# A change to a kernel

A Trainium2 kernel in raw Bass. Each change is traced through the code before it is run; then its result is given, and at the end why.

## The inputs

From the reference program:

~~~python
D_MODEL = 1024
BATCH = 1
SEQ = 512
DEPTH = 2
DEC_BATCH = 8
DEC_SEQ = 1
PAST_LEN = 2048
PAGE_SIZE = 128
N_A = DEPTH // 2
N_B = DEPTH - N_A
PLE_DIM = 256
EPS = 1e-6
GLA_HEADS = 4
GLA_DK = D_MODEL // 2
GLA_DV = D_MODEL
GLA_HK = GLA_DK // GLA_HEADS
GLA_HV = GLA_DV // GLA_HEADS
GATE_RANK = 16
GATE_NORM = 16.0
CHUNK = 64
GLA_IN = 2 * GLA_DK + 2 * GLA_DV + GATE_RANK
SB_HEADS = 16
SB_HD = D_MODEL // SB_HEADS
SB_WIDTH = SB_HEADS * SB_HD
Q_BLOCK = 128
SB_BIAS_INIT = -8.0
kernel_name = 'yoco_gla_stickbreaking_step'
_drawn_inputs = setup_inputs
def setup_inputs(seed: int = 0) -> dict:
    key = jax.random.key(seed)
    ks = jax.random.split(key, 24)
    n_pages = PAST_LEN // PAGE_SIZE
    n_pool = (DEC_BATCH * n_pages * 5) // 4
    def nrm(k, shape, scale=1.0):
        return jax.random.normal(k, shape, jnp.float32) * scale
    perm = jax.random.permutation(ks[5], n_pool)[:DEC_BATCH * n_pages]
    page_table = perm.reshape(DEC_BATCH, n_pages).astype(jnp.int32)
    return {
        'x_prompt': nrm(ks[0], (BATCH, SEQ, D_MODEL)),
        'x_sample': nrm(ks[1], (DEC_BATCH, DEC_SEQ, D_MODEL)),
        'state_gla': nrm(ks[2], (N_A, DEC_BATCH, GLA_HEADS, GLA_HK, GLA_HV), 0.3),
        'cache_k': nrm(ks[3], (n_pool, PAGE_SIZE, SB_HEADS, SB_HD)),
        'cache_v': nrm(ks[4], (n_pool, PAGE_SIZE, SB_HEADS, SB_HD)),
        'page_table': page_table,
        'p_prompt': nrm(ks[6], (DEPTH, BATCH, SEQ, PLE_DIM)),
        'p_sample': nrm(ks[7], (DEPTH, DEC_BATCH, DEC_SEQ, PLE_DIM)),
        'g_pre': 1.0 + nrm(ks[8], (DEPTH, D_MODEL), 0.05),
        'w_ple_gate': nrm(ks[9], (DEPTH, D_MODEL, D_MODEL), D_MODEL ** -0.5),
        'w_ple_up': nrm(ks[10], (DEPTH, PLE_DIM, D_MODEL), 0.5 * PLE_DIM ** -0.5),
        'g_ple': 1.0 + nrm(ks[11], (DEPTH, D_MODEL), 0.05),
        'gla_w_in': nrm(ks[12], (N_A, D_MODEL, GLA_IN), D_MODEL ** -0.5),
        'gla_w_gk2': nrm(ks[13], (N_A, GATE_RANK, GLA_DK), GATE_RANK ** -0.5),
        'gla_b_gk': nrm(ks[14], (N_A, GLA_DK), 0.1),
        'gla_g_out': 1.0 + nrm(ks[15], (N_A, GLA_HV), 0.05),
        'gla_w_out': nrm(ks[16], (N_A, GLA_DV, D_MODEL), 0.5 * GLA_DV ** -0.5),
        'g_kv': 1.0 + nrm(ks[17], (D_MODEL,), 0.05),
        'w_kv': nrm(ks[18], (D_MODEL, 2 * SB_WIDTH), D_MODEL ** -0.5),
        'sb_w_in': nrm(ks[19], (N_B, D_MODEL, 2 * SB_WIDTH), D_MODEL ** -0.5),
        'sb_bias': SB_BIAS_INIT + nrm(ks[22], (N_B, SB_HEADS), 0.3),
        'sb_w_out': nrm(ks[20], (N_B, SB_WIDTH, D_MODEL), 0.5 * SB_WIDTH ** -0.5),
        'g_final': 1.0 + nrm(ks[21], (D_MODEL,), 0.05),
    }
def setup_inputs(seed=0):
    import zlib
    import numpy as np
    out = dict(_drawn_inputs(seed))
    spreads = {}
    factors = {'cache_k': 8.0,
     'cache_v': 7.744,
     'g_ple': 8.0,
     'gla_g_out': 4.168,
     'sb_w_in': 8.0,
     'sb_bias': 8.0,
     'sb_w_out': 7.562}
    for name, (base, spread) in spreads.items():
        noise = np.random.default_rng([zlib.crc32(name.encode()), seed]).standard_normal(out[name].shape)
        drawn = base * np.exp(spread * noise) if base else spread * noise
        out[name] = __import__('jax').numpy.asarray(drawn.astype(out[name].dtype))
    for name, factor in factors.items():
        out[name] = (out[name] * factor).astype(out[name].dtype)
    return out
~~~

## The kernel

This version passes the check below. Parts that the changes do not touch are left out, as marked.

~~~python
import concourse.bass as bass
from concourse import mybir
from contextlib import ExitStack
F32 = mybir.dt.float32
F32R = mybir.dt.float32r
BF16 = mybir.dt.bfloat16
I32 = mybir.dt.int32
ALU = mybir.AluOpType
ACT = mybir.ActivationFunctionType
AX = mybir.AxisListType
P = 128
D = 1024
KT = D // P
NP_TOK = 512
NS = 8
# ... lines 16 to 25 left out
SH, HD = 16, 64
NPG = 16
PAST = P * NPG
NPAGES = NS * NPG
# ... lines 30 to 48 left out
S_BLOCKS = [(name, k) for name, n in S_STAGES for k in range(n)]
S_FIRST = {name: sum(n for _, n in S_STAGES[:i]) for i, (name, _) in enumerate(S_STAGES)}
S_DONE = {name: S_FIRST[name] + n for name, n in S_STAGES}
S_BANK = {"qk": 2, "v": 6, "g": 2, "wo": 5, "up": 6, "ple": 7, "q1": 5}
S_WIDE = S_FIRST["q1"]
NSB = len(S_BLOCKS)
# ... lines 55 to 59 left out
PAGES_THROUGH = {}
_n = 0
for _j in range(PHASES["g1"][0]):
    _n = min(NPAGES, _n + PAGES_AT.get(_j, 0))
    PAGES_THROUGH[_j] = _n
assert _n == NPAGES
FEW = PAGES_THROUGH[PHASES["up0"][0] - 1]
SLOT_OF = [i % 8 if i < S_WIDE else (i - S_WIDE) % 4 for i in range(NSB)]
SLOT_OF += [n % 4 if n < FEW else (4, 5, 6, 0, 1, 2, 3)[(n - FEW) % 7] for n in range(2 * NPAGES)]
SLOT_TURN, SLOT_LAST = [], []
for _e, _s in enumerate(SLOT_OF):
    _before = [i for i in range(_e) if SLOT_OF[i] == _s]
    SLOT_TURN.append(len(_before) + 1)
    SLOT_LAST.append(_before[-1] if _before else None)
QUAD = 4
PAIR_BUF, PAIR_TURN = {}, {}
for _p in range(1, NJOBS // 2):
    _first = PHASES[UNSPLIT[0]][0] // 2
    _native = _first <= _p < PHASES["K"][0] // 2
    PAIR_BUF[_p] = (_p - _first) % 4 if _native else _p % 2
    PAIR_TURN[_p] = sum(b == PAIR_BUF[_p] for b in PAIR_BUF.values())
ZW = NPG * P + SH
ZB = {0: (0, 0), 2: (0, P), 1: (1, 0), 3: (2, 0)}
PSEG = {0: 0, 2: 128, 1: 512, 3: 768}
SEG = {0: 0, 2: 129, 1: 514, 3: 771}
NZ = P * (1 + 2 + 3 + 4)
AB = {0: (3, 0), 1: (4, 0), 3: (4, 384), 2: (1, 256)}
AO = {0: 0, 1: 512, 3: 896, 2: 1024}
def phase_of(job):
    for name, (j0, n, m0) in PHASES.items():
        if j0 <= job < j0 + n:
            return name
    raise ValueError(job)
def tiles_through(job):
    if job < PHASES["q"][0]:
        return 1
    name = phase_of(job)
    j0, _, m0 = PHASES[name]
    return m0 + (job - j0 + 1) * (4 if name[:2] == "up" else 1)
def wide(job):
    return phase_of(job) in WITH_SAMPLES
def unsplit(job):
    return phase_of(job) in UNSPLIT
def splits_through(job):
    return sum(not unsplit(j) for j in range(job + 1))
def pages_at(job):
    return range(PAGES_THROUGH.get(job - 1, 0), PAGES_THROUGH.get(job, NPAGES))
def on_pool(n):
# ... lines 108 to 113 stand in the diff
    return 2 + next(j for j, n in PAGES_THROUGH.items() if n >= (b - 1) * NPG)
QUADS = NPAGES // QUAD
PER_SAMPLE = NPG // QUAD
class Steps:
    def __init__(self, engine, sem):
        self.engine, self.sem, self.n = engine, sem, 0
    def did(self, ins):
        self.n += 1
        ins.then_inc(self.sem, 1)
    def wait(self):
        self.engine.wait_ge(self.sem, self.n)
    def then(self, ins):
        self.did(ins)
        self.wait()
def build(nc, x_prompt, x_sample, state_gla, cache_k, cache_v, page_table, p_prompt, p_sample,
          g_pre, w_ple_gate, w_ple_up, g_ple, gla_w_in, gla_w_gk2, gla_b_gk, gla_g_out, gla_w_out,
          g_kv, w_kv, sb_w_in, sb_bias, sb_w_out, g_final,
          y_prompt, y_sample, st_prompt, st_sample, k_prompt, v_prompt, k_sample, v_sample):
    with ExitStack() as ctx:
        top = [(nc.sbuf_base + 63) // 64 * 64]
        def at(name, shape, dt, offset):
            return nc.alloc_sbuf_tensor_at(name, shape, dt, offset=offset)
        def size(shape, dt=F32):
            n = 2 if dt == BF16 else 4
            for s in shape[1:]:
                n *= s
            return (n + 63) // 64 * 64
        def new(name, shape, dt=F32):
            t = at(name, shape, dt, top[0])
            top[0] += size(shape, dt)
            assert top[0] <= nc.sbuf_usable_end, (name, top[0] - nc.sbuf_usable_end)
            return t
        hT = new("hT", [P, KT, T])
        off_raw = top[0]
        w_raw = new("w_raw", [P, 2, 2048])
        off_split = top[0]
        w_hi = [new(f"w_hi{i}", [P, 1024], F32R) for i in range(2)]
        w_lo = [new(f"w_lo{i}", [P, 1024], F32R) for i in range(2)]
        off_work = top[0]
        work = new("work", [P, 4, T])
        sqacc = new("sqacc", [P, T])
# ... lines 155 to 162 left out
        biasbc = new("biasbc", [P, SH])
        nbiasbc = new("nbiasbc", [P, SH])
        biascol = new("biascol", [P, 1])
        nbiascol = new("nbiascol", [P, 1])
        ptab = new("ptab", [1, NPAGES], I32)
# ... lines 168 to 172 left out
        slot = [new(f"slot{i}", [P, D]) for i in range(4)]
        off_zq = top[0]
        zs = new("zs", [P, ZW])
        zall = at("zall", [P, NPG, P], F32, off_zq)
# ... lines 177 to 240 left out
        slot += [at(f"slot{4 + i}", [P, D], F32, off_slots + (1 + i) % 4 * D * 4) for i in range(4)]
# ... lines 242 to 255 left out
        pp = [ctx.enter_context(nc.psum_tensor(f"pp{i}", [P, 2, 512], F32)) for i in range(4)]
# ... lines 257 to 262 left out
        def S(name):
            if name not in sems:
                sems[name] = ctx.enter_context(nc.semaphore(name))
            return sems[name]
# ... lines 267 to 286 left out
                    w_hi[j % 2][:].rearrange("p (k n) -> p k n", k=k),
                    w_lo[j % 2][:].rearrange("p (k n) -> p k n", k=k))
        def tokens_of(x_set):
            return T if x_set >= 3 else NP_TOK
        def x_parts(n):
            hi, lo = (xa_hi, xa_lo) if X_SETS[n // KT] == "A" else (xb_hi, xb_lo)
            t = tokens_of(n // KT)
            return hi[:, n % KT, 0:t], lo[:, n % KT, 0:t]
        def x_order(n):
            return X_SPLIT.index(n // KT) * KT + n % KT
        def x_whole(n):
            return xn[n // KT][:, n % KT, 0:tokens_of(n // KT)]
        def x_gain(n):
            g0 = X_GAIN[n // KT]
            if g0 is None:
                return None
            c = g0 + (n % 2 if g0 == GOUT else n % KT)
            return gcol[:, c:c + 1]
        def last_tile(name):
            j0, n, _ = PHASES[name]
            return tiles_through(j0 + n - 1)
        def halves(ap):
            return ap.rearrange("p (t n) -> p t n", t=2)
        def by_feature(ap):
            return ap.rearrange("p (v g t) -> p v g t", v=SV, g=GH)
        assert max(map(query_job, range(NS))) < PHASES["g1"][0]
        @block.sync
        def _(sp):
            for r0, n, v in ((0, 16, g_pre), (16, 16, g_ple), (32, 8, g_kv), (GFINAL, 8, g_final),
                             (GOUT, 2, gla_g_out), (BGK, 4, gla_b_gk)):
                flat = v if len(v.shape) == 1 else v.rearrange("a b -> (a b)")
                sp.dma_start(vrows[r0:r0 + n, :], flat.rearrange("(r c) -> r c", c=P)).then_inc(S("vec_in"), 16)
            sp.dma_start(biasrow[0:1, 0:SH], sb_bias).then_inc(S("bias_in"), 16)
            sp.wait_ge(S("s_zero"), 2)
            for g in range(GH):
                sp.dma_start(xs[SW * g:SW * g + NS, :], x_sample[:, 0, g * HV:(g + 1) * HV]).then_inc(S("xs_in"), 16)
            sp.dma_start(psS[0:NS, :], p_sample[0, :, 0, :]).then_inc(S("xs_in"), 16)
            def slot_free(e):
                before = SLOT_LAST[e]
                if before is None:
                    return
# ... lines 328 to 334 stand in the diff
                name, k = S_BLOCKS[i]
                w, c0 = {"qk": (gla_w_in[0], 0), "v": (gla_w_in[0], 1024), "g": (gla_w_in[0], 2048), "wo": (gla_w_out[0], 0),
                         "up": (w_ple_up[0], 0), "ple": (w_ple_gate[0], 0), "q1": (sb_w_in[0], 0)}[name]
                slot_free(i)
                sp.dma_start(slot[SLOT_OF[i]][:], w[k * P:(k + 1) * P, c0:c0 + D]).then_inc(S(f"slot_in{SLOT_OF[i]}"), 16)
            for i in range(S_FIRST["g"]):
                load_block(i)
                if i == 1:
                    sp.dma_start(w2[:, :], gla_w_gk2[0]).then_inc(S("w2_in"), 16)
                    sp.dma_start(ptab[0:1, :], page_table.rearrange("b n -> (b n)").rearrange("(o n) -> o n", o=1)).then_inc(S("ptab_in"), 16)
            sp.wait_ge(S("gcol_t"), 1)
            sp.dma_start(s0[:, :, :], state_gla[0].rearrange("b h k v -> k (b h) v")).then_inc(S("s0_in"), 16)
            for i in range(S_FIRST["g"], NSB):
                load_block(i)
            def load_page(n):
                idx = sp.value_load(ptab[0:1, n % NPAGES:n % NPAGES + 1], min_val=0, max_val=cache_k.shape[0] - 1)
                slot_free(NSB + n)
                s = SLOT_OF[NSB + n]
                src = cache_k if n < NPAGES else cache_v
                sp.dma_start(slot[s][:], src[bass.ds(idx, 1)].rearrange("o t h d -> (o t) (h d)")).then_inc(S(f"slot_in{s}"), 16)
            sp.wait_ge(S("ptab_in"), 16)
            for n in range(2 * NPAGES):
                if n == FEW:
                    sp.wait_ge(S("o_mm"), GH)
                    sp.wait_ge(S("st_out"), 16 * GH)
                load_page(n)
            sp.wait_ge(S("z_p"), SH)
            sp.dma_start(pin1[:, :, :], p_prompt[1, 0].rearrange("(b p) d -> p b d", p=P)).then_inc(S("p1_in"), 16)
            sp.dma_start(ps1[:, :], p_sample[1, :, 0, :]).then_inc(S("p1_in"), 16)
            for k in range(KT):
                sp.wait_ge(S("y_out"), k + 1)
                sp.dma_start(y_prompt[0].rearrange("(b p) d -> p b d", p=P)[:, :, k * P:(k + 1) * P],
                             ystage[:, :, k * P:(k + 1) * P]).then_inc(S("results"), 16)
            sp.dma_start(y_sample[:, 0, :], ysrow[:, :]).then_inc(S("results"), 16)
            sp.wait_ge(S("results"), 16 * (KT + 1))
            sp.wait_ge(S("st_out"), 16 * GH)
            sp.wait_ge(S("ss_out"), 16)
            sp.wait_ge(S("kv_ss"), 16 * 4)
            for e in range(4):
                sp.wait_ge(S(f"k_st{e}"), 16 * KT // 4)
            sp.wait_ge(S("v_st"), 16)
        @block.gpsimd
        def _(pool):
# ... lines 378 to 419 left out
            def multiply_pages(job):
                for n in pages_at(job):
                    if on_pool(n):
                        s = SLOT_OF[NSB + n]
                        pool.wait_ge(S("qb_in"), n // NPG + 1)
                        pool.wait_ge(S(f"slot_in{s}"), 16 * SLOT_TURN[NSB + n])
                        nc.gpsimd.tensor_tensor(slot[s][:], slot[s][:], qb[:, (n // NPG) % 2, :],
                                                ALU.mult).then_inc(S("k_mul_pool"), 1)
# ... lines 428 to 432 left out
            nc.gpsimd.memset(zs[:, NPG * P:ZW], 0.0).then_inc(S("zs_pad"), 1)
            pool.wait_ge(S("a_t"), 4)
            own.then(nc.gpsimd.memset(bmask, 0.0))
            part = bmask.rearrange("p (h d) -> p h d", d=HD)
            own.then(nc.gpsimd.affine_select(out=part, in_=part, compare_op=ALU.not_equal, fill=1.0, base=0,
                                             pattern=[[1, SH], [0, HD]], channel_multiplier=-1))
            own.then(nc.gpsimd.affine_select(out=part, in_=part, compare_op=ALU.not_equal, fill=1.0, base=32,
                                             pattern=[[1, SH], [0, HD]], channel_multiplier=-1))
            own.then(nc.gpsimd.affine_select(out=part, in_=part, compare_op=ALU.not_equal, fill=1.0, base=64,
                                             pattern=[[1, SH], [0, HD]], channel_multiplier=-1))
            nc.gpsimd.affine_select(out=part, in_=part, compare_op=ALU.not_equal, fill=1.0, base=96,
                                    pattern=[[1, SH], [0, HD]], channel_multiplier=-1).then_inc(S("bmask"), 1)
# ... lines 445 to 447 left out
        def _(act):
# ... lines 449 to 479 left out
            def x_hi(n, src):
# ... lines 481 to 484 left out
                else:
                    nc.scalar.activation(dst, src, ACT.Copy, scale=g).then_inc(S("x_hi"), 1)
# ... lines 487 to 504 left out
            def s_square(i, src):
                nc.scalar.activation(sgS[:], src, ACT.Square, accum_out=ssq[:, i:i + 1]).then_inc(S("s_sq"), 1)
# ... lines 507 to 518 left out
            nc.scalar.copy(biasbc[:], sC[:, 416:416 + SH])
            nc.scalar.activation(nbiasbc[:], sC[:, 416:416 + SH], ACT.Copy, scale=-1.0)
            nc.scalar.copy(biascol[:], sC[:, 432:433])
            nc.scalar.activation(nbiascol[:], sC[:, 432:433], ACT.Copy, scale=-1.0).then_inc(S("bias_out"), 1)
            for k in range(KT):
                act.wait_ge(S("x_T"), k + 1)
                x_hi(k, hT[:, k, 0:NP_TOK])
                square(k, hT[:, k, 0:NP_TOK])
            split_hi(0)
            split_hi(1)
            rms(0)
            split_hi(2)
            act.wait_ge(S("s_dz"), 1)
            own.then(nc.scalar.activation(deS[:], dzS[:], ACT.Abs))
            own.then(nc.scalar.activation(deS[:], deS[:], ACT.Exp, scale=-1.0))
            nc.scalar.activation(deS[:], deS[:], ACT.Ln, bias=1.0).then_inc(S("s_ln"), 1)
            split_hi(3)
            act.wait_ge(S("s_dz"), 2)
            nc.scalar.activation(deS[:], dzS[:], ACT.Exp, scale=1 / GATE_NORM).then_inc(S("s_dec"), 1)
            for j in range(4, 8):
                split_hi(j)
            act.wait_ge(S("s_used"), S_DONE["g"])
            act.wait_ge(S("s_rstd"), 1)
            nc.scalar.activation(sgS[:], sA["g"], ACT.Sigmoid, scale=srstd[:, 0:1]).then_inc(S("s_sig"), 1)
            act.wait_ge(S("s_new"), NS * GH)
            act.dma_start(st_sample[0].rearrange("b h k v -> k (b h) v"), s0[:, :, :]).then_inc(S("ss_out"), 16)
            act.wait_ge(S("s_o"), 1)
            act.wait_ge(S("s_gs"), 1)
            own.then(nc.scalar.activation(sgS[:], sB[:, HV:2 * HV], ACT.Square, accum_out=ssq[:, 1:2]))
            s_root(1, ssq[:, 1:2], HV)
            split_hi(8)
            split_hi(9)
            act.wait_ge(S("s_h"), 1)
            s_square(2, xs[:])
            act.wait_ge(S("s_fold"), 2)
            s_root(2, sC[:, 320:321], D)
            split_hi(10)
            act.wait_ge(S("s_used"), S_DONE["up"])
            nc.scalar.copy(upS[:], sA["up"]).then_inc(S("s_up"), 1)
            act.wait_ge(S("s_used"), S_DONE["ple"])
            act.wait_ge(S("s_rstd"), 3)
            nc.scalar.activation(sgS[:], sA["ple"], ACT.Sigmoid, scale=srstd[:, 2:3]).then_inc(S("s_sig"), 1)
            split_hi(11)
            act.wait_ge(S("s_h"), 2)
            s_square(3, xs[:])
            act.wait_ge(S("s_fold"), 3)
            s_root(3, sC[:, 320:321], D)
# ... lines 566 to 573 stand in the diff
                        query_out(b)
            def v_rows(u):
                act.wait_ge(S("v_t"), u + 1)
                if u == 0:
                    act.wait_ge(S("ss_out"), 16)
                nc.scalar.copy(vtok[:, :, u * P:(u + 1) * P], bank[4].rearrange("p (b n) -> p b n", b=TB)).then_inc(S("v_out"), 1)
            def decays_ln(h):
                if h == 0:
                    act.wait_ge(S("s_used"), S_WIDE)
                if h >= 2:
                    act.wait_ge(S("kdec"), h - 1)
                e = gE[h % 2]
                act.wait_ge(S("gk_out"), h + 1)
                own.then(nc.scalar.activation(e[:], gkT[:, h, :], ACT.Abs))
                own.then(nc.scalar.activation(e[:], e[:], ACT.Exp, scale=-1.0))
                nc.scalar.activation(e[:], e[:], ACT.Ln, bias=1.0).then_inc(S("gk_ln"), 1)
            def decays_exp(h):
                act.wait_ge(S("gk_d"), h + 1)
                if h == 0:
                    act.wait_ge(S("ss_out"), 16)
                nc.scalar.activation(dec[:, h, :], gkT[:, h, CH - 1:NP_TOK:CH], ACT.Exp, scale=1 / GATE_NORM)
                nc.scalar.activation(gE[h % 2][:], gkT[:, h, :], ACT.Exp, scale=1 / GATE_NORM)
                own.did(nc.scalar.activation(gD[h % 2][:], gD[h % 2][:], ACT.Exp, scale=1 / GATE_NORM))
                own.wait()
                nc.scalar.activation(gkT[:, h, :], gkT[:, h, :], ACT.Exp, scale=-1 / GATE_NORM).then_inc(S("gk_e"), 1)
            for u in range(1, 8):
                split_hi(PHASES["v"][0] + u + 1)
                v_rows(u - 1)
                if 2 <= u < 2 + GH:
                    decays_exp(u - 2)
                if 1 <= u <= GH:
                    decays_ln(u - 1)
                queries_at(PHASES["v"][0] + u)
            def o_copies(h):
                act.dma_start(st_prompt[0, 0, h], states[:, NCH - 1, :]).then_inc(S("st_out"), 16)
                act.wait_ge(S("o_mm"), h + 1)
                if h:
                    act.wait_ge(S("oss_mm"), h)
                nc.scalar.copy(qT[:, h, :], bank[6])
                nc.scalar.copy(kT[:, h, :], bank[7])
                nc.scalar.activation(work[:, 0, 0:NP_TOK], bank[6], ACT.Square)
                nc.scalar.activation(work[:, 1, 0:NP_TOK], bank[7], ACT.Square).then_inc(S("o_out"), 1)
# ... lines 616 to 619 left out
            for u in range(8):
                h = u // 2
                split_hi(PHASES["g"][0] + u + 1)
                if u == 0:
                    v_rows(7)
                if u >= 2:
                    act.wait_ge(S("silu"), u - 1)
                act.wait_ge(S("evac"), PHASES["g"][2] + u + 1)
                sigmoid_tile(u, gT[:, u, :], work[:, 2 + u % 2, 0:NP_TOK])
                if u % 2 == 0:
                    if h:
                        act.wait_ge(S("st_step"), h * NCH)
                        o_copies(h - 1)
                    act.wait_ge(S("kd_t"), h + 1)
                    nc.scalar.copy(kdtok[:, h % 2].rearrange("p b n -> p (b n)"), bank[4]).then_inc(S("kd_out"), 1)
                elif h:
                    o_rms(h - 1)
                queries_at(PHASES["g"][0] + u)
            act.wait_ge(S("mm"), last_tile("g"))
            act.dma_start(pin0[:, :, :], p_prompt[0, 0].rearrange("(b p) d -> p b d", p=P)).then_inc(S("p_in"), 16)
            act.wait_ge(S("st_step"), GH * NCH)
            o_copies(GH - 1)
            split_hi(PHASES["up0"][0] + 1)
            act.wait_ge(S("pt"), 1)
            nc.scalar.copy(pT_hi[:, 0, :], bank[5]).then_inc(S("pt_hi"), 1)
            o_rms(GH - 1)
            load_pair(PHASES["wo0"][0] // 2 + 1)
            act.wait_ge(S("pt"), 2)
            nc.scalar.copy(pT_hi[:, 1, :], bank[5]).then_inc(S("pt_hi"), 1)
            queries_at(PHASES["up0"][0])
            queries_at(PHASES["up0"][0] + 1)
            act.wait_ge(S("gated"), GH)
            for i in range(KT):
                x_hi(KT + i, gT[:, i, :])
            def loads_at(j):
                if j == PHASES["wo0"][0]:
                    load_pair(j // 2 + 2)
                if j % 2 == 0 and j // 2 + 3 <= PHASES["K"][0] // 2 + 1:
                    load_pair(j // 2 + 3)
            for u in range(8):
                j = PHASES["wo0"][0] + u
                loads_at(j)
# ... lines 662 to 667 stand in the diff
                loads_at(j)
                if u == 0:
                    rms(1)
                act.wait_ge(S("evac"), tiles_through(j))
                sigmoid_tile(8 + u, work[:, 2 + u % 2, 0:NP_TOK], work[:, 2 + u % 2, 0:NP_TOK])
# ... lines 673 to 684 stand in the diff
                dst = V1[:, :, u * P:(u + 1) * P]
                if t == 0:
                    act.wait_ge(S("a_s"), 1)
                if t >= 8:
                    act.wait_ge(S(f"k_st{u % 4}"), 32)
                act.wait_ge(S("kv_t"), t + 1)
                nc.scalar.copy(dst, bank[4].rearrange("p (b n) -> p b n", b=TB))
                if t % 4 == 0 and t:
                    act.wait_ge(S("kv_ss"), 16 * (t // 4))
                nc.scalar.copy(sqacc[0:NS, (t % 4) * P:(t % 4 + 1) * P], bank[5][0:NS, 0:P]).then_inc(S("kv_out"), 1)
                act.wait_ge(S("kv_out"), t + 1)
                if t < 8:
                    act.dma_start(k_prompt[0].rearrange("(b p) h d -> p b (h d)", p=P)[:, :, u * P:(u + 1) * P],
                                  dst).then_inc(S(f"k_st{u % 4}"), 16)
                if t % 4 == 3:
                    out = (k_sample if t < 8 else v_sample)[:, 0].rearrange("b h d -> b (h d)")
                    c0 = (u - 3) * P
                    act.dma_start(out[:, c0:c0 + 512], sqacc[0:NS, 0:512]).then_inc(S("kv_ss"), 16)
                if t == 15:
                    act.dma_start(v_prompt[0].rearrange("(b p) h d -> p b (h d)", p=P), V1[:, :, :]).then_inc(S("v_st"), 16)
            def sample_sigmoids(g):
                act.wait_ge(S("z_t"), g + 1)
                c = slice(g * 512, (g + 1) * 512)
                nc.scalar.activation(scum[:, c], bank[6 + g % 2], ACT.Sigmoid, bias=nbiascol[:], scale=-HD ** -0.5)
                nc.scalar.activation(ssig[:, c], bank[6 + g % 2], ACT.Sigmoid, bias=biascol[:],
                                     scale=HD ** -0.5).then_inc(S("s1_sig"), 1)
            def sample_weights_out(g):
                act.wait_ge(S("a_t"), g + 1)
                nc.scalar.copy(zs[:, g * 512:(g + 1) * 512], bank[6 + g % 2]).then_inc(S("zs_out"), 1)
            def head_sigmoids(h):
                act.wait_ge(S("z_p"), h + 1)
                if h >= 2:
                    act.wait_ge(S("at_t"), h - 1)
                for q in (0, 2, 1, 3):
                    bk, c0 = ZB[q]
                    n = (q + 1) * P
                    nc.scalar.activation(pcum[h % 2][:, SEG[q]:SEG[q] + n], bank[bk][:, c0:c0 + n], ACT.Sigmoid,
                                         bias=nbiasbc[:, h:h + 1], scale=-HD ** -0.5)
                for bk, c0, n in ((0, 0, 512), (1, 512, 256), (2, 768, 512)):
                    last = nc.scalar.activation(psig[h % 2][:, c0:c0 + n], bank[bk][:, 0:n], ACT.Sigmoid,
                                                bias=biasbc[:, h:h + 1], scale=HD ** -0.5)
                last.then_inc(S("sig_p"), 1)
            def head_weights(h):
                act.wait_ge(S("at_t"), h + 1)
                if h:
                    act.wait_ge(S("o_p"), h)
                for bk, b0, c0, n in ((3, 0, 0, 512), (4, 0, 512, 512), (1, 256, 1024, 256)):
                    last = nc.scalar.copy(pat[:, c0:c0 + n], bank[bk][:, b0:b0 + n])
                last.then_inc(S("at_out"), 1)
            for i in range(24):
# ... lines 735 to 740 stand in the diff
                    sigmoid_tile(16 + i, g1T[:, i, :], work[:, 2 + i % 2, :])
                    if i in (1, 2):
                        sample_sigmoids(2 * i - 2)
                        sample_sigmoids(2 * i - 1)
                    if i >= 4:
                        x_hi(4 * KT + 2 * i - 8, hT[:, 2 * i - 8, :])
                        x_hi(4 * KT + 2 * i - 7, hT[:, 2 * i - 7, :])
                    if i in (5, 6):
                        sample_weights_out(2 * i - 10)
                        sample_weights_out(2 * i - 9)
                if 7 <= i < 23:
                    split_hi(j + 1)
                if i >= KV_LAG + 8:
                    kv_tile(i - KV_LAG - 8)
            for t in range(16 - KV_LAG, 16):
                kv_tile(t)
            head_sigmoids(0)
            for h in range(SH):
                if h + 1 < SH:
                    head_sigmoids(h + 1)
                head_weights(h)
            for c in range(2):
                act.wait_ge(S("pt"), 3 + c)
                nc.scalar.copy(pT1_hi[:, c, 0:NP_TOK], bank[4 + c])
                nc.scalar.copy(pT1_hi[:, c, NP_TOK:T], bank[(3, 6)[c]][:, 0:NS]).then_inc(S("pt_hi"), 1)
            act.wait_ge(S("v_used"), NPAGES // QUAD)
            split_hi(PHASES["up1"][0])
            split_hi(PHASES["up1"][0] + 1)
            split_hi(PHASES["wo1"][0])
            act.wait_ge(S("so1_used"), NS)
            for i in range(KT):
                x_hi(5 * KT + i, g1T[:, i, :])
            for u in range(8):
                j = PHASES["wo1"][0] + u
                split_hi(j + 1)
                act.wait_ge(S("evac"), tiles_through(j))
                x_hi(6 * KT + u, hT[:, u, :])
                square(3 * KT + u, hT[:, u, :])
            for u in range(8):
                j = PHASES["ple1"][0] + u
                split_hi(j + 1)
# ... lines 782 to 793 left out
        def _(dve):
# ... lines 795 to 835 left out
            nc.vector.tensor_copy(biasrow[0:1, SH:P].rearrange("o (b h) -> o b h", h=SH),
                                  biasrow[0:1, 0:SH].unsqueeze(1).to_broadcast([1, NS - 1, SH])).then_inc(S("bias_row"), 1)
# ... lines 838 to 884 left out
                                                   bank[4 + h][:, b % 2 * HV:(b % 2 + 1) * HV], ALU.mult, ALU.add).then_inc(S("s_new"), 1)
            q_out(0)
            for h in range(GH):
                dve.wait_ge(S("gk_mm"), h + 1)
                nc.vector.tensor_scalar(gkT[:, h, :], bank[4 + h], gcol[:, BGK + h:BGK + h + 1], None, ALU.add).then_inc(S("gk_out"), 1)
            dve.wait_ge(S("s_dec"), 1)
            dve.wait_ge(S("s0_in"), 16)
            for h in range(GH):
                sample_states(2 * h)
                sample_states(2 * h + 1)
                split_lo(PHASES["q"][0] + h + 2)
                if h < GH - 1:
                    q_out(h + 1)
            dve.wait_ge(S("s_sig"), 1)
            nc.vector.scalar_tensor_tensor(gS[:], sA["g"], srstd[:, 0:1], sgS[:], ALU.mult, ALU.mult).then_inc(S("s_gs"), 1)
            normed(PHASES["k"][0], kT[:, 0, :])
            s_recip(1)
            nc.vector.scalar_tensor_tensor(ogS[:], sB[:, HV:2 * HV], srstd[:, 1:2], gS[:], ALU.mult, ALU.mult).then_inc(S("s_og"), 1)
            split_lo(8)
            normed(PHASES["k"][0] + 1, kT[:, 1, :])
            dve.wait_ge(S("s_t"), 3)
            s_stationary(hsB, GOUT)
            split_lo(9)
            dve.wait_ge(S("s_used"), S_DONE["wo"])
            nc.vector.tensor_tensor(xs[:], xs[:], sA["wo"], ALU.add).then_inc(S("s_h"), 1)
            normed(PHASES["k"][0] + 2, kT[:, 2, :])
            dve.wait_ge(S("s_t"), 4)
            s_stationary(hsA, 16)
            s_recip(2)
            split_lo(10)
            normed(PHASES["k"][0] + 3, kT[:, 3, :])
            dve.wait_ge(S("s_up"), 1)
            dve.wait_ge(S("s_sig"), 2)
            own.then(nc.vector.tensor_tensor(sgS[:], sgS[:], upS[:], ALU.mult))
            nc.vector.tensor_tensor(xs[:], xs[:], sgS[:], ALU.add).then_inc(S("s_h"), 1)
            split_lo(11)
            normed(PHASES["v"][0], work[:, 2, :])
            dve.wait_ge(S("s_t"), 5)
            s_stationary(hsB, 8)
            nc.vector.tensor_copy(hT[:, :, NP_TOK:T].rearrange("p (g v) t -> p v g t", v=SV),
                                  by_feature(sB[:, 0:HV])[:, :, :, 0:NS]).then_inc(S("s_h"), 1)
            s_recip(3)
# ... lines 927 to 932 stand in the diff
                    else:
                        dve.wait_ge(S("qb_in"), b + 1)
                        dve.wait_ge(S(f"slot_in{SLOT_OF[NSB + n]}"), 16 * SLOT_TURN[NSB + n])
                        own.then(nc.vector.tensor_tensor(at, at, qb[:, b % 2, :], ALU.mult))
                    nc.vector.tensor_reduce(zall[:, n % NPG, b * SH:(b + 1) * SH], at.rearrange("p (h d) -> p h d", d=HD),
                                            AX.X, ALU.add).then_inc(S("k_used"), 1)
            def decays_sum(h):
                g = gkT[:, h, :]
                dve.wait_ge(S("gk_ln"), h + 1)
                if h == 0:
                    dve.wait_ge(S("masks"), 1)
                own.then(nc.vector.scalar_tensor_tensor(g, g, 0.0, gE[h % 2][:], ALU.min, ALU.subtract))
                own.then(nc.vector.tensor_tensor_scan(g, chmask[:], g, 0.0, ALU.mult, ALU.add))
                chunks = g.rearrange("p (c n) -> p c n", n=CH)
                nc.vector.tensor_tensor(gD[h % 2][:].rearrange("p (c n) -> p c n", n=CH),
                                        chunks[:, :, CH - 1:CH].to_broadcast([P, NCH, CH]), chunks,
                                        ALU.subtract).then_inc(S("gk_d"), 1)
            def decayed(h):
                dve.wait_ge(S("gk_e"), h + 1)
                nc.vector.tensor_tensor(qT[:, h, :], qT[:, h, :], gE[h % 2][:], ALU.mult)
                nc.vector.tensor_tensor(gkT[:, h, :], gkT[:, h, :], kT[:, h, :], ALU.mult)
                nc.vector.tensor_tensor(kT[:, h, :], kT[:, h, :], gD[h % 2][:], ALU.mult).then_inc(S("kdec"), 1)
            for u in range(1, 8):
                j = PHASES["v"][0] + u
                split_lo(j + 1)
                if u >= 2:
                    dve.wait_ge(S("v_t"), u - 1)
                normed(j, work[:, 2 + u % 2, :])
                if u == 1:
                    dve.wait_ge(S("s_used"), S_DONE["q1"])
                    nc.vector.tensor_scalar(q1L[:], sA["q1"], srstd[:, 3:4], None, ALU.mult).then_inc(S("s_q1"), 1)
                score_pages(j)
                if 3 <= u < 3 + GH:
                    decayed(u - 3)
                if 1 <= u <= GH:
                    decays_sum(u - 1)
            def state_steps(h):
                if h:
                    dve.wait_ge(S("st_out"), 16 * h)
                    dve.wait_ge(S("o_mm"), h)
                for c in range(NCH):
                    kv = chunk_bank(c)
                    if c % 4 == 0:
                        dve.wait_ge(S("kv_mm"), h * NCH + c + 4)
                    if c == 0:
                        ins = nc.vector.tensor_copy(states[:, 0, :], kv)
                    else:
                        dve.wait_ge(S("st_step"), h * NCH + c)
                        ins = nc.vector.scalar_tensor_tensor(states[:, c, :], states[:, c - 1, :],
                                                             dec[:, h, c:c + 1], kv, ALU.mult, ALU.add)
                    ins.then_inc(S("st_step"), 1)
# ... lines 984 to 1011 left out
            def embed_lo(hi, lo, src, done):
                ins = nc.vector.tensor_tensor(lo, src, hi.bitcast(F32), ALU.subtract)
                if done:
                    ins.then_inc(S("p_ready"), 1)
            def up_tiles(j, dst):
                for c in range(4):
                    m = tiles_through(j) - 4 + c
                    dve.wait_ge(S("mm"), m + 1)
                    if wide(j):
                        ins = nc.vector.tensor_copy(halves(dst[c]), pp[m % 2][:, :, 0:H2])
                    else:
                        ins = nc.vector.tensor_copy(dst[c], bank[m % 2])
                    ins.then_inc(S("evac"), 1)
# ... lines 1025 to 1127 left out
            for h in range(SH):
# ... lines 1129 to 1132 left out
                if h + 1 < SH:
# ... lines 1134 to 1136 left out
            gate_pair(SH // 2 - 1)
# ... lines 1138 to 1170 left out
        def _(pe):
# ... lines 1172 to 1182 left out
            def s_rows(name, hs):
                n = dict(S_STAGES)[name]
                out = sA[name]
                for k in range(n):
                    i = S_FIRST[name] + k
                    pe.wait_ge(S(f"slot_in{SLOT_OF[i]}"), 16 * SLOT_TURN[i])
                    w = slot[SLOT_OF[i]]
# ... lines 1190 to 1297 left out
            nc.tensor.matmul(sC[:, 416:416 + SH], ones[0:1, :], biasrow[0:1, 0:SH], start=True, stop=True)
# ... lines 1299 to 1450 left out
                        gla_output(h - 1)
                    gla_scores(h)
                else:
                    if h:
                        gla_square_sum(h - 1)
                    gla_states(h)
                queries_at(PHASES["g"][0] + u)
            def embedded(pin, c, bk):
                for b in range(TB):
                    last = nc.tensor.transpose(bank[bk][:, b * P:(b + 1) * P], pin[:, b, c * P:(c + 1) * P], ident[:])
                return last
            gla_output(GH - 1)
            pe.wait_ge(S("p_in"), 16)
            embedded(pin0, 0, 5).then_inc(S("pt"), 1)
            gla_square_sum(GH - 1)
            pe.wait_ge(S("p_ready"), 1)
            embedded(pin0, 1, 5).then_inc(S("pt"), 1)
            for u in range(2):
                up_product(PHASES["up0"][0] + u, pT_hi, pT_lo, 2)
                queries_at(PHASES["up0"][0] + u)
            for u in range(8):
                product(PHASES["wo0"][0] + u, KT, wait_x=(u == 0))
                if u:
                    add_squares(1, u - 1)
                queries_at(PHASES["wo0"][0] + u)
            for u in range(8):
                product(PHASES["ple0"][0] + u, 2 * KT, wait_x=(u == 0))
                if u == 0:
                    add_squares(1, KT - 1)
                else:
                    add_squares(2, u - 1)
                queries_at(PHASES["ple0"][0] + u)
            for u in range(8):
                product(PHASES["q1"][0] + u, 3 * KT, wait_x=(u == 0))
                if u == 0:
                    add_squares(2, KT - 1)
                queries_at(PHASES["q1"][0] + u)
            def kv_transposes(t):
                pe.wait_ge(S("evac"), PHASES["K"][2] + t + 1)
                if t:
                    pe.wait_ge(S("kv_out"), t)
# ... lines 1492 to 1498 stand in the diff
                for c in range(4):
                    last = nc.tensor.transpose(bank[6 + g % 2][:, c * P:(c + 1) * P], zall[:, g * 4 + c, :], ident[:])
                last.then_inc(S("z_t"), 1)
            def sample_weights_back(g):
                if g == 0:
                    pe.wait_ge(S("a_s"), 1)
                if g >= 2:
                    pe.wait_ge(S("zs_out"), g - 1)
                for c in range(4):
                    j = g * 4 + c
                    last = nc.tensor.transpose(bank[6 + g % 2][:, c * P:(c + 1) * P], ssig[:, j * P:(j + 1) * P], ident[:])
                last.then_inc(S("a_t"), 1)
            def scores(h):
                i, r = h // 2, (h % 2) * HD
                if h:
                    pe.wait_ge(S("sig_p"), h)
                for q in (0, 2, 1, 3):
                    bk, c0 = ZB[q]
                    n = (q + 1) * P
                    nc.tensor.matmul(bank[bk][:, c0 + n - P:c0 + n], identb[:], maskneg[:],
                                     start=(q != 2), stop=False, skip_group_check=True)
                for q in (0, 2, 1, 3):
                    bk, c0 = ZB[q]
                    n = (q + 1) * P
                    last = nc.tensor.matmul(bank[bk][:, c0:c0 + n], q1T[r:r + HD, i, q * P:(q + 1) * P],
                                            K1T[r:r + HD, i, 0:n], start=False, stop=True, skip_group_check=True)
                last.then_inc(S("z_p"), 1)
            def weights_back(h):
                pe.wait_ge(S("a_p"), h + 1)
                if h:
                    pe.wait_ge(S("at_out"), h)
                pe.wait_ge(S("sig_p"), min(h + 2, SH))
                for kb in range(TB):
                    bk, c0 = AB[kb]
                    for q in range(kb, TB):
                        last = nc.tensor.transpose(bank[bk][:, c0 + (q - kb) * P:c0 + (q - kb + 1) * P],
                                                   psig[h % 2][:, PSEG[q] + kb * P:PSEG[q] + (kb + 1) * P], ident[:])
                last.then_inc(S("at_t"), 1)
            def values(h):
                r = (h % 2) * HD
                pe.wait_ge(S("at_out"), h + 1)
                if h >= 2 and h % 2 == 0:
                    pe.wait_ge(S("u1_out"), h // 2)
                for kb in range(TB):
                    n = (TB - kb) * P
                    last = nc.tensor.matmul(bank[5][r:r + HD, kb * P:NP_TOK], V1[:, kb, h * HD:(h + 1) * HD],
# ... lines 1545 to 1547 left out
            def value_quad(m0):
                b, j0 = m0 // NPG, m0 % NPG
                e0 = NSB + NPAGES + m0
                for e in range(e0, e0 + QUAD):
                    pe.wait_ge(S(f"slot_in{SLOT_OF[e]}"), 16 * SLOT_TURN[e])
                if j0 == 0 and b:
                    pe.wait_ge(S("so1_used"), b)
                for t in range(2):
                    for g in range(QUAD):
                        c = (j0 + g) * P + b * SH
                        last = nc.tensor.matmul(pp[3][32 * g:32 * g + 32, t, :], zs[:, c:c + 32],
                                                slot[SLOT_OF[e0 + g]][:, t * 512:(t + 1) * 512],
                                                start=(j0 == 0), stop=(j0 == NPG - QUAD), skip_group_check=True)
# ... lines 1561 to 1588 left out
            for h in range(SH):
                if h + 1 < SH:
# ... lines 1591 to 1643 left out
~~~

## The check

Each version is built for the chip and then run in the instruction-level simulator with its race detector on. The run must end, and the outputs must be finite and agree with the reference within bounds. A version can fail by a data race, a semaphore race, a deadlock, NaN or inf, wrong values, a read of memory that it has not written, or a refusal by the build. The simulator fills memory that was never written with NaN and refuses most reads of bytes that still belong to an earlier tile.

## Change 1, to the kernel above

~~~diff
--- before.py
+++ after.py
@@ -108,6 +108,10 @@
     return all(n - pages[0] < 2 for pages in map(pages_at, PAGES_THROUGH) if n in pages)
 def pool_pages(n):
     return sum(on_pool(i) for i in range(n))
+def on_act(n):
+    return any(len(pages) == 4 and n == pages[0] for pages in map(pages_at, PAGES_THROUGH))
+def summed_by_act(n):
+    return sum(on_act(i) for i in range(n))
 def query_job(b):
     if b < 2:
         return PHASES["v"][0] + 2
@@ -328,7 +332,11 @@
                 if before < NSB:
                     sp.wait_ge(S("s_used"), before + 1)
                 elif before < NSB + NPAGES:
-                    sp.wait_ge(S("k_used"), before - NSB + 1)
+                    n = before - NSB
+                    if on_act(n):
+                        sp.wait_ge(S("k_act"), summed_by_act(n + 1))
+                    else:
+                        sp.wait_ge(S("k_used"), n + 1 - summed_by_act(n + 1))
                 else:
                     sp.wait_ge(S("v_used"), (before - NSB - NPAGES) // QUAD + 1)
             def load_block(i):
@@ -566,8 +574,17 @@
             def query_out(b):
                 act.wait_ge(S("qb_mm"), b + 1)
                 if b >= 2:
-                    act.wait_ge(S("k_used"), (b - 1) * NPG)
+                    act.wait_ge(S("k_used"), (b - 1) * NPG - summed_by_act((b - 1) * NPG))
                 nc.scalar.copy(qb[:, b % 2, :].rearrange("p (t n) -> p t n", t=2), pp[1][:, :, :]).then_inc(S("qb_in"), 1)
+            def sum_page(job):
+                for n in filter(on_act, pages_at(job - 1)):
+                    act.wait_ge(S("k_mul_pool"), pool_pages(n + 1))
+                    b = n // NPG
+                    for h in range(SH):
+                        part = slot[SLOT_OF[NSB + n]][:, h * HD:(h + 1) * HD]
+                        ins = nc.scalar.activation(part, part, ACT.Copy,
+                                                   accum_out=zall[:, n % NPG, b * SH + h:b * SH + h + 1])
+                    ins.then_inc(S("k_act"), 1)
             def queries_at(j):
                 for b in range(NS):
                     if query_job(b) == j:
@@ -662,6 +679,7 @@
                 act.wait_ge(S("evac"), tiles_through(j))
                 x_hi(2 * KT + u, hT[:, u, 0:NP_TOK])
                 square(KT + u, hT[:, u, 0:NP_TOK])
+                sum_page(j)
                 queries_at(j)
             for u in range(8):
                 j = PHASES["ple0"][0] + u
@@ -673,12 +691,14 @@
                 act.wait_ge(S("h_new"), u + 1)
                 x_hi(3 * KT + u, hT[:, u, :])
                 square(2 * KT + u, hT[:, u, :])
+                sum_page(j)
                 queries_at(j)
             for u in range(8):
                 j = PHASES["q1"][0] + u
                 loads_at(j)
                 if u == 0:
                     rms(2)
+                sum_page(j)
                 queries_at(j)
             def kv_tile(t):
                 u = t % 8
@@ -735,6 +755,8 @@
                 j = PHASES["g1"][0] + i
                 if i < 8:
                     loads_at(j)
+                    if i == 0:
+                        sum_page(j)
                     act.wait_ge(S("evac"), tiles_through(j))
                     if i >= 2:
                         act.wait_ge(S("silu"), 8 + i - 1)
@@ -927,6 +949,8 @@
             def score_pages(job, part=0, parts=1):
                 pages = pages_at(job - 1)
                 for n in pages[len(pages) * part // parts:len(pages) * (part + 1) // parts]:
+                    if on_act(n):
+                        continue
                     at, b = slot[SLOT_OF[NSB + n]][:], n // NPG
                     if on_pool(n):
                         dve.wait_ge(S("k_mul_pool"), pool_pages(n + 1))
@@ -1492,7 +1516,8 @@
                 token_major(K1T[:, t, :] if t < 8 else work[:, 2 + t % 2, :], S("kv_t"))
             def sample_scores_back(g):
                 if g == 0:
-                    pe.wait_ge(S("k_used"), NPAGES)
+                    pe.wait_ge(S("k_used"), NPAGES - summed_by_act(NPAGES))
+                    pe.wait_ge(S("k_act"), summed_by_act(NPAGES))
                     pe.wait_ge(S("r_sqrt"), 3)
                 if g >= 2:
                     pe.wait_ge(S("s1_sig"), g - 1)
~~~

### Trace

1. Hunks in order.
   - `on_act(n)` and `summed_by_act(n)`: page predicates.
   - `slot_free`: key-page reuse of a slot now waits on `k_act` or on a reduced `k_used`.
   - `query_out`: reduced `k_used` value; new `sum_page`, which touches `slot[...]`, `zall` columns, `k_mul_pool`, `k_act`.
   - Four `sum_page(j)` call sites: wo0, ple0, q1, and g1 at `i == 0`.
   - `score_pages`: VectorE skips `on_act` pages.
   - `sample_scores_back`: PE waits on both counters.

2. Is every `on_act` page multiplied by Pool? `on_act` needs `n == pages[0]` of a job with four pages. `on_pool` needs `n - pages[0] < 2`, and for the first page that is 0 < 2. So each such page has `qb` applied by `multiply_pages`, with one `k_mul_pool` increment. `sum_page` waits `pool_pages(n + 1)`, which includes page n itself. That is the wait VectorE used for the same page. The SBUF bytes ScalarE reads are therefore complete products.

3. Arithmetic of one summed page. Sixteen activations run over `slot[:, h*64:(h+1)*64]`, h = 0, 7, 15 giving columns 0:64, 448:512, 960:1024. Each is Copy with scale 1 and no bias, and its accumulator output goes to `zall[:, n % 16, b*16 + h]`. For n = 37, b = 2, the place is row 5, columns 32 to 47. The removed reduction wrote `zall[:, n % NPG, b * SH:(b + 1) * SH]`: the same 16 cells in the same head order. The Trainium skill's ScalarE activation tables page states that the accumulator output adds the fp32 results along the free dim. The values match up to rounding.

4. Legality. Slot and `zall` are F32 in SBUF, both at all 128 partitions. In-place activation is already present as `activation(deS[:], deS[:], ACT.Exp, scale=-1.0)`, and `accum_out` to one column appears in `s_square`. Copy is one of the cheap functions found in each table set. Is there a read after write among the sixteen? Heads use disjoint columns and distinct accumulator cells, so none reads what an earlier one wrote.

5. Does one `k_act` increment on head 15 cover heads 0 to 14? The Trainium skill's PSUM page calls the ScalarE queue strict FIFO, and engine-attached updates fire on completion of that instruction. The kernel also has one increment after four `decays_exp` activations. The increment stands for the whole page.

6. Slot reuse counts. Suppose a four-page job starts at page 40 and k such pages precede it. Page 40 is `on_act`: the reload waits `k_act >= k+1`, which only the ScalarE finish of 40 makes true. Page 41 waits `k_used >= 42 - (k+1)`; VectorE increments once for each non-act page in order, and pages 0 to 41 hold exactly that many. Last page 127: `128 - summed_by_act(128)`. Each counter has one engine incrementing it in order, so no other increment can stand in. Reusing the bytes by DMA after ScalarE's in-place write is ordered by `k_act`.

7. Could `qb` be overwritten while Pool still reads it for an `on_act` page? `query_out(b)` overwrites `qb[b % 2]`, last used by sample b-2, whose pages lie below `(b-1)*16`. The reduced `k_used` covers VectorE's pages only. For act pages, the printed end of `query_job` gives job j+2, where j is the first with `PAGES_THROUGH[j] >= (b-1)*16`. `sum_page(j+1)` handles pages of job j, earlier on the same ScalarE queue, and there waits for Pool's product. So ScalarE has already observed Pool's read of `qb` before it issues the copy. Closed, provided job j+1 has a call.

8. Which jobs have calls? wo0, ple0, q1 all eight each, and g1 at `i == 0`. They sum the pages of the last up0 job, wo0, ple0 and q1 through its last job. A four-page job before the last up0 one would have no `sum_page` and its `k_act` count would never arrive. `PAGES_AT` is in lines left out. The total is 128 pages. Twenty-four jobs of four make 96, leaving 32, which suits sixteen jobs of two in late v, g and up0, where only four slots are in use before `FEW`. This fits the calls but is not printed proof.

9. Deadlock among the engines at 4 pages per job. ScalarE at job j waits for Pool on page n, first of job j-1. Pool needs its load, on a seven-slot ring, which needs page n-7 finished. With four per job, n-7 lies in job j-3, second page, which VectorE does at job j-2. The other three pages of job j-1 are n+1 to n+3; their slots come from n-6 to n-4, and n-4 is the act page of job j-2, summed by ScalarE at job j-1. So ScalarE never waits on itself. First trip at wo0 `u == 0`: SP's stop at `FEW` needs `o_mm` = 4 and `st_out` = 64, and ScalarE issues the last `st_out` transfer in `o_copies(GH - 1)` before wo0. Last trip, g1 `i == 0`: page first of the last q1 job, loaded likewise.
   Within wo0, `sum_page` follows the `evac` wait and `x_hi`, and in ple0 follows `h_new`, so ScalarE's contribution to job j is already issued. In q1 it comes before `queries_at`; the query that a page of sample b needs is issued about two jobs after 16(b-1) pages, while page 16b comes about four jobs after, so its `qb_in` is already given. Pool's own order stands in lines left out.

10. `zall` consumers. PE waits `k_used` for 128 minus the act pages and `k_act` for all act pages before the first transpose of `zall`. Every cell then has a writer: VectorE skips exactly those for which ScalarE runs. ScalarE later overwrites the overlaid `zs` after `a_t`, following these transposes. The Pool memset starts at column `NPG * P`, beyond `zall`. VectorE and ScalarE write different columns of the same rows, so no bytes are shared.

11. Are there other waits on `k_used`? The printed ones are in `slot_free`, `query_out` and `sample_scores_back`, all changed. Left-out lines of Pool, VectorE or PE might hold another; nothing printed shows it. `n` in `slot_free` is local to that function, and `load_page` keeps its own.

12. Weighing. No fault follows from the printed lines. The riskiest new access is the in-place ScalarE write to a slot beside Pool's product and SP's next load; `act.wait_ge(S("k_mul_pool"), pool_pages(n + 1))` closes the front and `sp.wait_ge(S("k_act"), summed_by_act(n + 1))` the back. What remains is a hang if a four-page job lies outside the called jobs or an old `k_used` wait is hidden. The forecast is a pass.

Verdict before the run: it passes the check (chance of passing: 80 in 100).

### Result

The version passed the check. It also gave the right result on a Trainium2 chip.

## Why change 1 passed

A near version failed with a data race:

~~~text
RaceCondition: Single-core race (core 0)
READ(slot3_80) without proper synchronization with prior op WRITE(slot3_80) that updates slot_in3 to 448, but this READ only waited on slot_in3 >= 432. The prior op is SDMA packets on HWDGE queue of SP (qSPDynamicHW) engines 0,1,2,3,4,5,6,7,8,9,10,11,12,13,14,15 (#195 on engine 0).
Prior Instruction I-2235 :  SP DMACopy out=[dt.float32@slot3_80_set:[[1024, 128], [1, 1024]], R64[SP_bcreg0_lo:SP_bcreg0_hi]] in=[dt.float32@in_cache_v_dram_set:R[SP_tmp_2233][[1024, 128], [1, 1024]], R64[SP_bcreg0_lo:SP_bcreg0_hi]] queue=qSPDynamicHW mode=Copy oob_is_err=True cce_op=AluOpType.bypass single_packet=False ant_dge_precooked=True  update:S[slot_in3]+=16
[cut]
~~~

From that version to this one:

~~~diff
--- before.py
+++ after.py
@@ -756,5 +756,6 @@
                 if i < 8:
                     loads_at(j)
-                    sum_page(j)
+                    if i == 0:
+                        sum_page(j)
                     act.wait_ge(S("evac"), tiles_through(j))
                     if i >= 2:
~~~

The easy break is where `sum_page` is called in g1. `pages_at(job)` returns `range(PAGES_THROUGH.get(job - 1, 0), PAGES_THROUGH.get(job, NPAGES))`, and the table's keys stop at the job before g1. At `i == 0` `sum_page` asks for the last q1 job, which is correct. At `i == 1` it would get `range(128, 128)`, empty. From `i == 2` both keys are missing, so it would get `range(0, 128)`: every `on_act` page again. The deciding rule comes from the code: the defaults 0 and `NPAGES` make every job from the second past the table mean all pages, and `if i == 0:` prevents that.

The near version lacked that line. On the repeats `k_mul_pool` has long been reached, so its wait holds nothing back, and the slots by then take value pages. The message fits: the prior write is a `cache_v` load raising `slot_in3` to 448 (28 loads of 16), while the read was ordered only after 432 (27). The printed part does not name the reader; likely it is a `sum_page` activation. Repeats would also have rewritten `zall` and `slot` and overcounted `k_act`; no run shows that.

In this version each act page is summed once, bounded by `k_mul_pool` before and by `k_act` in `slot_free`, with PE waiting on both counters before `zall`.

The trace in hindsight. The forecast was right. Steps 2, 6 and 10 decided it: Pool's product before the sum, `k_act` before reload, both counters before the transposes. Step 8 listed "g1 at `i == 0`" but did not evaluate `pages_at` past the table, so the riskiest place went unexamined.

Step 5 is false in "one increment after four `decays_exp` activations": there are two, since the third goes through `own.did` and `own.wait()` before the fourth raises `gk_e`. Its conclusion stands.

Step 8's "sixteen jobs of two" was a guess from left-out `PAGES_AT`; step 9 also assumed four pages per job and rested on Pool's unseen order. The result settles the doubts about an uncalled four-page job and a hidden old `k_used` wait hanging the run, not the guessed page distribution.

To carry over. When work is moved to a helper called per job, evaluate its index function at the jobs beyond its table, defaults included, and count how often each item is processed.
